# Up-projection start: operand splits and weight fetches interleaved with the first blocks' products inside the ordered section

A Trainium2 kernel in Tile, reviewed for correctness before it was run.

## The reference

~~~python
import math
import jax, jax.numpy as jnp
from jax import lax
import numpy as np
D_MODEL = 1024
BATCH = 1
SEQ = 1024
DEPTH = 1
HEAD_DIM = 64
ATTN_GROUPS = ((128, 1), (512, 4), (2048, 16))
ATTN_HEADS_PER_GROUP = 4
ATTN_HEADS = ATTN_HEADS_PER_GROUP * len(ATTN_GROUPS)
ATTN_WIDTH = ATTN_HEADS * HEAD_DIM
BAND_BLOCK = 128
RET_HEADS = 6
RET_QK_DIM = 64
RET_V_DIM = 128
RET_QK_WIDTH = RET_HEADS * RET_QK_DIM
RET_V_WIDTH = RET_HEADS * RET_V_DIM
RET_CHUNK = 128
MEM_LEN = 256
MEM_HEADS = 4
MEM_HEAD_DIM = 128
MEM_WIDTH = MEM_HEADS * MEM_HEAD_DIM
N_BRANCHES = 3
IN_WIDTH = 3 * ATTN_WIDTH + 2 * RET_QK_WIDTH + 2 * RET_V_WIDTH + MEM_WIDTH
D_FF = 2816
CONV_WIDTH = 3
ROPE_THETA = 10000.0
EPS = 1e-6
NEG_INF = -1e30
kernel_name = 'hybrid_dilated_retention_memory_encoder'
def rms_norm(x, g):
    xf = x.astype(jnp.float32)
    y = xf * lax.rsqrt(jnp.mean(xf * xf, axis=-1, keepdims=True) + EPS)
    return (y * g.astype(jnp.float32)).astype(x.dtype)
def rotary(x, pos):
    d = x.shape[-1]
    inv = ROPE_THETA ** (-jnp.arange(0, d, 2, dtype=jnp.float32) / d)
    ang = pos.astype(jnp.float32)[:, None] * inv[None, :]
    cos, sin = jnp.cos(ang), jnp.sin(ang)
    x1, x2 = jnp.split(x.astype(jnp.float32), 2, axis=-1)
    return jnp.concatenate([x1 * cos - x2 * sin, x1 * sin + x2 * cos], axis=-1).astype(x.dtype)
def _heads(t, n):
    B, S, _ = t.shape
    return t.reshape(B, S, n, -1).transpose(0, 2, 1, 3)
def _merge_heads(t):
    B, H, S, d = t.shape
    return t.transpose(0, 2, 1, 3).reshape(B, S, H * d)
def banded_attention(q, k, v, half):
    B, H, L, hd = q.shape
    nb = -(-L // BAND_BLOCK)
    Lp = nb * BAND_BLOCK
    span = BAND_BLOCK + 2 * half
    qb = jnp.pad(q, ((0, 0), (0, 0), (0, Lp - L), (0, 0))).reshape(B, H, nb, BAND_BLOCK, hd)
    pad_kv = ((0, 0), (0, 0), (half, Lp - L + half), (0, 0))
    kp = jnp.pad(k, pad_kv)
    vp = jnp.pad(v, pad_kv)
    key_idx = jnp.arange(nb)[:, None] * BAND_BLOCK + jnp.arange(span)[None, :]
    kb = jnp.take(kp, key_idx, axis=2)
    vb = jnp.take(vp, key_idx, axis=2)
    q_pos = jnp.arange(Lp).reshape(nb, BAND_BLOCK)
    k_pos = key_idx - half
    valid = ((jnp.abs(q_pos[:, :, None] - k_pos[:, None, :]) <= half)
             & (k_pos[:, None, :] >= 0) & (k_pos[:, None, :] < L))
    s = jnp.einsum('bhnqd,bhnkd->bhnqk', qb, kb).astype(jnp.float32) * (hd ** -0.5)
    s = jnp.where(valid, s, NEG_INF)
    lse = jax.nn.logsumexp(s, axis=-1)
    p = jnp.exp(s - lse[..., None]).astype(v.dtype)
    o = jnp.einsum('bhnqk,bhnkd->bhnqd', p, vb)
    o = o.reshape(B, H, Lp, hd)[:, :, :L]
    lse = lse.reshape(B, H, Lp)[:, :, :L]
    return o, lse
def dilated_group_attention(q, k, v, window, dilation):
    B, H, S, hd = q.shape
    half = window // (2 * dilation)
    L = S // dilation
    def to_residue(t):
        return t.reshape(B, H, L, dilation, hd).transpose(0, 1, 3, 2, 4).reshape(B, H * dilation, L, hd)
    o, lse = banded_attention(to_residue(q), to_residue(k), to_residue(v), half)
    o = o.reshape(B, H, dilation, L, hd).transpose(0, 1, 3, 2, 4).reshape(B, H, S, hd)
    lse = lse.reshape(B, H, dilation, L).transpose(0, 1, 3, 2).reshape(B, H, S)
    return o, lse
def dilated_attention_branch(q, k, v):
    B, _, S, _ = q.shape
    outs, lses = [], []
    for g, (window, dilation) in enumerate(ATTN_GROUPS):
        hs = slice(g * ATTN_HEADS_PER_GROUP, (g + 1) * ATTN_HEADS_PER_GROUP)
        o, lse = dilated_group_attention(q[:, hs], k[:, hs], v[:, hs], window, dilation)
        outs.append(o)
        lses.append(lse)
    alpha = jax.nn.softmax(jnp.stack(lses, axis=0), axis=0)
    y = jnp.stack(outs, axis=0) * alpha[..., None].astype(q.dtype)
    return y.transpose(1, 3, 0, 2, 4).reshape(B, S, ATTN_WIDTH)
def retention_chunkwise(q, k, v, log_gamma, include_diag):
    B, H, S, dk = q.shape
    dv = v.shape[-1]
    C = RET_CHUNK
    N = S // C
    qc = q.reshape(B, H, N, C, dk)
    kc = k.reshape(B, H, N, C, dk)
    vc = v.reshape(B, H, N, C, dv)
    idx = jnp.arange(C, dtype=jnp.float32)
    diff = idx[:, None] - idx[None, :]
    mask = diff >= 0 if include_diag else diff > 0
    decay_in = jnp.where(mask[None], jnp.exp(log_gamma[:, None, None] * jnp.where(mask, diff, 0.0)[None]), 0.0)
    s = jnp.einsum('bhncd,bhnmd->bhncm', qc, kc).astype(jnp.float32) * decay_in[None, :, None]
    inner = jnp.einsum('bhncm,bhnme->bhnce', s, vc.astype(jnp.float32))
    zeta = jnp.exp(log_gamma[:, None] * (C - 1.0 - idx)[None, :])
    kv = jnp.einsum('bhncd,bhnce->bhnde', kc.astype(jnp.float32) * zeta[None, :, None, :, None],
                    vc.astype(jnp.float32))
    chunk_decay = jnp.exp(log_gamma * C)[None, :, None, None]
    def step(state, kv_n):
        return state * chunk_decay + kv_n, state
    _, prev = lax.scan(step, jnp.zeros((B, H, dk, dv), jnp.float32), kv.transpose(2, 0, 1, 3, 4))
    prev = prev.transpose(1, 2, 0, 3, 4)
    xi = jnp.exp(log_gamma[:, None] * (idx + 1.0)[None, :])
    cross = jnp.einsum('bhncd,bhnde->bhnce', qc.astype(jnp.float32), prev) * xi[None, :, None, :, None]
    return (inner + cross).reshape(B, H, S, dv)
def retention_branch(q, k, v, gate, decay_fwd, decay_bwd, g_ret):
    lg_f = jax.nn.log_sigmoid(decay_fwd.astype(jnp.float32))
    lg_b = jax.nn.log_sigmoid(decay_bwd.astype(jnp.float32))
    y_f = retention_chunkwise(q, k, v, lg_f, True)
    flip = lambda t: jnp.flip(t, axis=2)
    y_b = flip(retention_chunkwise(flip(q), flip(k), flip(v), lg_b, False))
    y = y_f + y_b
    mu = jnp.mean(y, axis=-1, keepdims=True)
    var = jnp.mean(jnp.square(y - mu), axis=-1, keepdims=True)
    y = (y - mu) * lax.rsqrt(var + EPS)
    y = _merge_heads(y) * g_ret.astype(jnp.float32)
    return (y * jax.nn.silu(gate.astype(jnp.float32))).astype(gate.dtype)
def memory_cross_attention(q, mem_n, w_mem_kv):
    km, vm = jnp.split(mem_n @ w_mem_kv, 2, axis=-1)
    km = _heads(km, MEM_HEADS)
    vm = _heads(vm, MEM_HEADS)
    s = jnp.einsum('bhsd,bhmd->bhsm', q, km).astype(jnp.float32) * (MEM_HEAD_DIM ** -0.5)
    p = jax.nn.softmax(s, axis=-1).astype(vm.dtype)
    return _merge_heads(jnp.einsum('bhsm,bhmd->bhsd', p, vm))
def depthwise_conv(u, w, b):
    C = u.shape[-1]
    out = lax.conv_general_dilated(
        u, w[:, None, :].astype(u.dtype), window_strides=(1,),
        padding=((CONV_WIDTH // 2, CONV_WIDTH // 2),),
        dimension_numbers=('NWC', 'WIO', 'NWC'), feature_group_count=C)
    return out + b
def hybrid_layer(h, mem, g_mix, w_in, w_mem_kv, g_mem, decay_fwd, decay_bwd, g_ret,
                 w_proj_attn, w_proj_ret, w_proj_mem, w_gate, b_gate, w_out,
                 g_ffn, w_up, conv_w, conv_b, w_down):
    B, S, _ = h.shape
    pos = jnp.arange(S)
    n = rms_norm(h, g_mix)
    proj = n @ w_in
    sizes = [ATTN_WIDTH, ATTN_WIDTH, ATTN_WIDTH, RET_QK_WIDTH, RET_QK_WIDTH, RET_V_WIDTH, RET_V_WIDTH]
    cuts = []
    acc = 0
    for s_ in sizes:
        acc += s_
        cuts.append(acc)
    qa, ka, va, qr, kr, vr, gr, qm = jnp.split(proj, cuts, axis=-1)
    qa = rotary(_heads(qa, ATTN_HEADS), pos)
    ka = rotary(_heads(ka, ATTN_HEADS), pos)
    y_a = dilated_attention_branch(qa, ka, _heads(va, ATTN_HEADS))
    qr = rotary(_heads(qr, RET_HEADS), pos)
    kr = rotary(_heads(kr, RET_HEADS), pos) * (RET_QK_DIM ** -0.5)
    y_r = retention_branch(qr, kr, _heads(vr, RET_HEADS), gr, decay_fwd, decay_bwd, g_ret)
    y_m = memory_cross_attention(_heads(qm, MEM_HEADS), rms_norm(mem, g_mem), w_mem_kv)
    gates = jax.nn.sigmoid(n @ w_gate + b_gate).reshape(B, S, N_BRANCHES, D_MODEL)
    merged = (gates[:, :, 0] * (y_a @ w_proj_attn)
              + gates[:, :, 1] * (y_r @ w_proj_ret)
              + gates[:, :, 2] * (y_m @ w_proj_mem))
    h = h + merged @ w_out
    u = depthwise_conv(rms_norm(h, g_ffn) @ w_up, conv_w, conv_b)
    a, b = jnp.split(u, 2, axis=-1)
    return h + (jax.nn.silu(a) * b) @ w_down
def setup_inputs(seed: int = 0) -> dict:
    key = jax.random.key(seed)
    ks = jax.random.split(key, 24)
    f32 = jnp.float32
    def nrm(k, shape, fan_in):
        return jax.random.normal(k, shape, f32) * (fan_in ** -0.5)
    def gain(k, shape):
        return 1.0 + 0.01 * jax.random.normal(k, shape, f32)
    a = 5.0 + jnp.arange(RET_HEADS, dtype=f32)
    decay_logit = jnp.log(2.0 ** a - 1.0)
    return {
        'x': jax.random.normal(ks[0], (BATCH, SEQ, D_MODEL), f32),
        'mem': jax.random.normal(ks[1], (BATCH, MEM_LEN, D_MODEL), f32),
        'g_mix': gain(ks[2], (DEPTH, D_MODEL)),
        'w_in': nrm(ks[3], (DEPTH, D_MODEL, IN_WIDTH), D_MODEL),
        'w_mem_kv': nrm(ks[4], (DEPTH, D_MODEL, 2 * MEM_WIDTH), D_MODEL),
        'g_mem': gain(ks[5], (DEPTH, D_MODEL)),
        'ret_decay_fwd': decay_logit[None] + 0.1 * jax.random.normal(ks[6], (DEPTH, RET_HEADS), f32),
        'ret_decay_bwd': decay_logit[None] + 0.1 * jax.random.normal(ks[7], (DEPTH, RET_HEADS), f32),
        'g_ret': gain(ks[8], (DEPTH, RET_V_WIDTH)),
        'w_proj_attn': nrm(ks[9], (DEPTH, ATTN_WIDTH, D_MODEL), ATTN_WIDTH),
        'w_proj_ret': nrm(ks[10], (DEPTH, RET_V_WIDTH, D_MODEL), RET_V_WIDTH),
        'w_proj_mem': nrm(ks[11], (DEPTH, MEM_WIDTH, D_MODEL), MEM_WIDTH),
        'w_gate': nrm(ks[12], (DEPTH, D_MODEL, N_BRANCHES * D_MODEL), D_MODEL),
        'b_gate': 0.01 * jax.random.normal(ks[13], (DEPTH, N_BRANCHES * D_MODEL), f32),
        'w_out': nrm(ks[14], (DEPTH, D_MODEL, D_MODEL), D_MODEL),
        'g_ffn': gain(ks[15], (DEPTH, D_MODEL)),
        'w_up': nrm(ks[16], (DEPTH, D_MODEL, 2 * D_FF), D_MODEL),
        'conv_w': nrm(ks[17], (DEPTH, CONV_WIDTH, 2 * D_FF), CONV_WIDTH),
        'conv_b': 0.01 * jax.random.normal(ks[18], (DEPTH, 2 * D_FF), f32),
        'w_down': nrm(ks[19], (DEPTH, D_FF, D_MODEL), D_FF),
        'g_final': gain(ks[20], (D_MODEL,)),
    }
def reference(x, mem, g_mix, w_in, w_mem_kv, g_mem, ret_decay_fwd, ret_decay_bwd, g_ret,
              w_proj_attn, w_proj_ret, w_proj_mem, w_gate, b_gate, w_out,
              g_ffn, w_up, conv_w, conv_b, w_down, g_final):
    h = x
    for l in range(DEPTH):
        h = hybrid_layer(h, mem, g_mix[l], w_in[l], w_mem_kv[l], g_mem[l],
                         ret_decay_fwd[l], ret_decay_bwd[l], g_ret[l],
                         w_proj_attn[l], w_proj_ret[l], w_proj_mem[l], w_gate[l], b_gate[l], w_out[l],
                         g_ffn[l], w_up[l], conv_w[l], conv_b[l], w_down[l])
    return rms_norm(h, g_final)
_first_inputs = setup_inputs
def setup_inputs(seed=0):
    import zlib
    import numpy as np
    out = dict(_first_inputs(seed))
    spreads = {}
    factors = {'g_mix': 7.438,
     'g_mem': 25.08,
     'g_ret': 36.847,
     'b_gate': 30.552,
     'g_ffn': 38.157,
     'conv_b': 37.709,
     'g_final': 34.861}
    for name, (base, spread) in spreads.items():
        noise = np.random.default_rng([zlib.crc32(name.encode()), seed]).standard_normal(out[name].shape)
        drawn = base * np.exp(spread * noise) if base else spread * noise
        out[name] = __import__('jax').numpy.asarray(drawn.astype(out[name].dtype))
    for name, factor in factors.items():
        out[name] = (out[name] * factor).astype(out[name].dtype)
    return out
_narrow_inputs = setup_inputs
def setup_inputs(seed=0):
    out = dict(_narrow_inputs(seed))
    wider = {'g_mem': 3.2, 'g_ret': 4.75, 'g_ffn': 4.55, 'conv_b': 4.54, 'g_final': 6.64}
    for name, times in wider.items():
        mean = out[name].mean()
        out[name] = (mean + times * (out[name] - mean)).astype(out[name].dtype)
    return out
_drawn_inputs = setup_inputs
def setup_inputs(seed=0):
    import zlib
    import numpy as np
    out = dict(_drawn_inputs(seed))
    spreads = {}
    factors = {}
    for name, (base, spread) in spreads.items():
        noise = np.random.default_rng([zlib.crc32(name.encode()), seed]).standard_normal(out[name].shape)
        drawn = base * np.exp(spread * noise) if base else spread * noise
        out[name] = __import__('jax').numpy.asarray(drawn.astype(out[name].dtype))
    for name, factor in factors.items():
        out[name] = (out[name] * factor).astype(out[name].dtype)
    return out
~~~

## The kernel before

This version passed the check below.

Parts that the change does not touch are left out, as marked.

~~~python
from collections import deque
from contextlib import ExitStack, contextmanager
import numpy as np
import concourse.bass as bass
import concourse.tile as tile
from concourse import mybir
from concourse.masks import make_identity
from concourse._compat import with_exitstack
F32 = mybir.dt.float32
F32R = mybir.dt.float32r
AF = mybir.ActivationFunctionType
ALU = mybir.AluOpType
AX = mybir.AxisListType
P = 128
D = 1024
S = 1024
KT = D // P
NT = S // P
MEM = 256
DFF = 2816
NEG = -1e30
EPS = 1e-6
AH_W = 768
OFF_QA, OFF_KA, OFF_VA = 0, 768, 1536
OFF_QR, OFF_KR, OFF_VR, OFF_GR, OFF_QM = 2304, 2688, 3072, 3840, 4608
HALF = 512
GA = 6
PAIRS = [(g, s) for s in range(2) for g in range(3)]
def shape_tables():
# ... lines 30 to 33 left out
    cosT = np.tile(cos, (4, 1))
# ... lines 35 to 121 left out
def encoder_block(ctx: ExitStack, tc: tile.TileContext, x, mem, vec, w_mix, w_gate, w_pa, w_pr, w_pm,
                  w_out, w_mlp, g_final, t_rope, t_mask, t_ret, t_zeta, out):
    nc = tc.nc
    PS = bass.MemoryType.PSUM
    out = out[0]
    def pool(name, **kw):
        kw.setdefault("bufs", 1)
        return tc.tile_pool(name=name, reuse_waits="tile", **kw)
    cst = ctx.enter_context(tc.tile_pool(name="cst", bufs=1))
    dram = ctx.enter_context(tc.tile_pool(name="dram", bufs=1, space=bass.MemoryType.DRAM))
    ident = cst.tile([P, P], F32, name="ident")
    make_identity(nc, ident)
    vt = cst.tile([P, 248], F32, name="vec")
# ... lines 135 to 137 left out
    nhalf = cst.tile([P, 16], F32, name="nhalf")
    nc.gpsimd.memset(nhalf, -0.5)
    yr_d = dram.tile([768, S], F32, name="yr_d")
    ya_d = dram.tile([768, S], F32, name="ya_d")
    ym_d = dram.tile([512, S], F32, name="ym_d")
    qkv_d = dram.tile([18 * P, S], F32, name="qkv_d")
    u_d = dram.tile([6 * P, S], F32, name="u_d")
    sg_d = dram.tile([3 * D, S], F32, name="sg_d")
    def mm3(o, lh, ll, rh, rl, first, last, skip=False):
        kw = dict(skip_group_check=True) if skip else {}
        nc.tensor.matmul(o, lh, rh, start=first, stop=False, **kw)
        nc.tensor.matmul(o, lh, rl, start=False, stop=False, **kw)
        nc.tensor.matmul(o, ll, rh, start=False, stop=last, **kw)
    def hilo(hi, lo, src):
        nc.scalar.copy(hi, src)
        nc.vector.tensor_sub(lo, src, hi.bitcast(F32))
    class WStream:
# ... lines 155 to 167 left out
        def split(self, src, a, b):
            h = self.wp.tile([P, a, b], F32R, name="wh", tag="wh", bufs=self.bufs)
            l = self.wp.tile([P, a, b], F32R, name="wl", tag="wl", bufs=self.bufs)
            hilo(h, l, src)
            return h, l
        def _load(self):
            parts, alt = self.loads[len(self.raw)]
            n = sum(a * b for _, a, b in parts)
            if alt:
                t = self.alt.tile([P, n], F32, name="wraw2", tag="wraw2", bufs=2)
            else:
                t = self.rp.tile([P, n], F32, name="wraw", tag="wraw", bufs=self.raw_bufs)
# ... lines 180 to 187 left out
        def _prep(self):
# ... lines 189 to 191 left out
            self.done.append(fn(*(self.raw[i] for i in need)))
        def get(self, ahead=2, lead=1):
            i = self.i
            self.i += 1
# ... lines 196 to 205 left out
    def rstd_of(pl, ssq, n, scale, bufs=2):
        r = pl.tile([P, n], F32, name="rstd", tag="rstd", bufs=bufs)
# ... lines 208 to 210 left out
    def diag_of(pl, r, bufs):
        dg = pl.tile([P, P], F32, name="dg", tag="dg", bufs=bufs)
        nc.vector.tensor_scalar(dg, ident, r[:, 0:1], None, op0=ALU.mult)
        return dg
    def norm_of(pl, xt, scaled=None):
        ssq = pl.tile([P, 1], F32, name="ssq", tag="ssq", bufs=2)
        junk = pl.tile([P, D], mybir.dt.bfloat16, name="junk", tag="junk", bufs=1)
# ... lines 218 to 234 left out
    W = WStream(ctx.enter_context(pool("w_p")), ctx.enter_context(pool("wr_p", side="right")))
# ... lines 236 to 239 left out
    def pair_items(w, a, b):
        def x1(r1):
            return W.split(r1.rearrange("p (a b) -> p a b", b=P), 8, P)
        def x4(r2):
            return W.split(r2[:, HALF:].rearrange("p (a b) -> p a b", b=P), 4, P)
        def s13(r1, r2):
            a11, a21, a22 = r1[:, :HALF], r2[:, :HALF], r2[:, HALF:]
            add(a22, a21, a22)
            add(a21, a11, a21)
        def s24(r1, r2):
            a11, a12, a22 = r1[:, :HALF], r1[:, HALF:], r2[:, HALF:]
            add(a11, a22, a11)
# ... lines 252 to 263 left out
        return rest
    def wget():
        return W.get(ahead=4, lead=0)
    NG = 3 * KT // 2
# ... lines 268 to 275 left out
    NB = DFF // P
    NPRE = 4
# ... lines 278 to 283 left out
    def down_items():
# ... lines 285 to 289 left out
        def s21(r2, a11):
# ... lines 291 to 293 left out
            return two(r2)
        def s34(r1, r2):
            a11, a12, a21, a22 = r1[:, :HALF], r1[:, HALF:], r2[:, :HALF], r2[:, HALF:]
            add(a11, a11, a21)
# ... lines 298 to 310 left out
    def ab(name, dt=F32, shape=(P, S)):
        return ab_p.tile(list(shape), dt, name=name, tag="ab", bufs=8)
    rn = ExitStack()
    n_p = rn.enter_context(pool("n_p"))
    nTh = [n_p.tile([P, S], F32R, name=f"nTh{k}", tag="n", bufs=16) for k in range(KT)]
    nTl = [n_p.tile([P, S], F32R, name=f"nTl{k}", tag="n", bufs=16) for k in range(KT)]
    mk_s = ExitStack()
    mk_p = mk_s.enter_context(pool("mk", side="right"))
    mask = mk_p.tile([P, 7, P], F32, name="mask")
    pm = ExitStack()
    psA = pm.enter_context(pool("psA", space=PS))
    def acc():
        return psA.tile([P, HALF], F32, name="acc", tag="acc", bufs=2)
    psb = {}
    def small_ps(tag):
        return lambda: psb["pool"].tile([P, HALF], F32, name="ps" + tag, tag=tag, bufs=psb["bufs"][tag])
# ... lines 327 to 332 left out
    rope = com.tile([P, 2, S], F32, name="rope")
    rett = com.tile([P, 4, P], F32, name="rett")
    zeta = com.tile([P, 12], F32, name="zeta")
# ... lines 336 to 338 left out
    kmr = [ck.tile([P, 4, MEM], F32R, name="km" + t, tag="km" + t) for t in "hl"]
    vmr = [ck.tile([P, 2, HALF], F32R, name="vm" + t, tag="vm" + t) for t in "hl"]
# ... lines 341 to 343 left out
    xt = [ab(f"x{t}") if t < 6 else xp.tile([P, D], F32, name=f"x{t}", tag="x", bufs=2) for t in range(NT)]
# ... lines 345 to 352 left out
    mh = xp.tile([P, KT, MEM], F32R, name="mh", tag="mh")
    ml = xp.tile([P, KT, MEM], F32R, name="ml", tag="ml")
# ... lines 355 to 386 left out
    lg = com.tile([P, 18], F32, name="lg")
    nc.sync.dma_start(lg, vec[:, 230:248])
    def sm18(nm):
        return com.tile([P, 18], F32, name=nm)
# ... lines 391 to 408 left out
    gcd = com.tile([P, 6], F32, name="gcd")
# ... lines 410 to 422 left out
    def perm_out(t, dil, h):
        L = S // dil
# ... lines 425 to 428 left out
    def rotary(dst, dil=1, scale=None):
        def ev(ps, h):
            c = slice(h * HALF, (h + 1) * HALF)
            sw = com.tile([P, HALF], F32, name="sw", tag="sw", bufs=2)
            t = com.tile([P, HALF], F32, name="rt", tag="rt", bufs=1)
# ... lines 434 to 477 left out
    def dense_ret_gate(st):
        st["g"] = None
        def gev(i):
            def ev(ps, h):
                if st["g"] is None:
                    st["g"] = st["pool"].tile([P, 2, S], F32, name="g", tag="g", bufs=1)
# ... lines 484 to 486 left out
    def attn_ret(j, st, bp):
        loc = {}
        def decays():
            dt = loc["dt"] = bp.tile([P, 2, P], F32, name="dt", tag="dt")
            xi = loc["xi"] = bp.tile([P, 2, 2, P], F32, name="xi", tag="xi")
# ... lines 492 to 499 left out
            loc["kz"] = bp.tile([P, NT, 2, P], F32, name="kz", tag="kz")
            loc["st"] = [bp.tile([P, NT, P], F32, name="stt", tag="st", bufs=2) for _ in range(2)]
            loc["qx"] = [bp.tile([P, S], F32, name="qx", tag="qx", bufs=2) for _ in range(2)]
            loc["yn"] = bp.tile([P, NT, 2, P], F32, name="yn", tag="yn")
            loc["bn"] = bp.tile([P, 2 * NT, 6], F32, name="bn", tag="bn", bufs=2)
            loc["mv"] = bp.tile([P, 2, 2, 4, 2], F32, name="mv", tag="mv", bufs=2)
        def knat(b):
# ... lines 507 to 511 left out
            for i in range(2):
                for d in range(2):
# ... lines 514 to 516 left out
                    if d == 0:
                        nc.scalar.activation(o, src, AF.Copy, scale=z)
                    else:
                        nc.vector.tensor_scalar(o, src, z, None, op0=ALU.mult)
        def kv(i, b):
# ... lines 522 to 528 left out
            if b == 0:
                nc.gpsimd.memset(s_[0:64, 0, :], 0.0)
                nc.scalar.copy(s_[0:64, 1:5, :], pv[0:64])
                nc.scalar.copy(s_[64:P, 0:3, :], pv[64:P, 1:4])
            else:
                nc.gpsimd.memset(s_[64:P, 7, :], 0.0)
                nc.scalar.copy(s_[0:64, 5:8, :], pv[0:64, 0:3])
# ... lines 536 to 551 left out
        def chunk(i, b):
# ... lines 553 to 558 left out
            pr = bp.tile([P, 4, P], F32, name="pr", tag="pr", bufs=2)
            nc.vector.tensor_tensor(pr, pv, loc["dt"][:, i, None].to_broadcast([P, 4, P]), op=ALU.mult)
            loc["pr", i, b] = pr
        def chunk_y(i, b):
            pr = loc.pop(("pr", i, b))
            yp = psy()
            yv = yp.rearrange("p (n c) -> p n c", n=4)
# ... lines 566 to 581 left out
        def finish(b, i):
# ... lines 583 to 591 left out
            o = bp.tile([P, HALF], F32, name="yo", tag="yo", bufs=2)
            nc.vector.scalar_tensor_tensor(o, pt, gret[:, h:h + 1], st["g"][:, i, b * HALF:(b + 1) * HALF],
                                           op0=ALU.mult, op1=ALU.mult)
            nc.gpsimd.dma_start(yr_d[h * P:(h + 1) * P, b * HALF:(b + 1) * HALF], o)
        steps = [decays, lambda: knat(0), lambda: knat(1)]
        for i in range(2):
            steps += [lambda i=i: kv(i, 0), lambda i=i: kv(i, 1), lambda i=i: scan(i)]
            steps += [lambda i=i: (qxi(i, 0), qxi(i, 1))]
        ib = [(i, b) for b in range(2) for i in range(2)]
        def second(n):
            if n < 4:
                chunk(*ib[n])
            if n > 0:
                i, b = ib[n - 1]
                chunk_y(i, b)
                finish0(b, i)
        steps += [lambda n=n: second(n) for n in range(5)]
        return steps, [silu] + 6 * [lambda: None] + [lambda b=b, i=i: finish(b, i) for b in range(2) for i in range(2)]
    DIL = (1, 4, 16)
    def dense_attn(i):
        g, s = pairs[i]
        def one(j):
            box = {}
            def ev(ps, h):
                if h == 0:
                    box["t"] = ab("qkv"[j])
                t = box["t"]
                (copy_T(t, DIL[g]) if j == 2 else rotary(t, DIL[g]))(ps, h)
                if h == 1:
                    nc.gpsimd.dma_start(qkv_d[(3 * i + j) * P:(3 * i + j + 1) * P, :], t)
            return proj_T(ev)
        return one(0) + one(1) + one(2)
    def tiles_of(g):
        r = []
        for t in range(8):
            if g == 0:
                k0 = min(max(128 * t - 64, 0), S - 256)
                m = 2 if t == 0 else (4 if t == 7 else 0)
                r.append((128 * t, k0, 2, m))
            elif g == 1:
                r.append((128 * t, 256 * (t // 2), 2, 2 + 2 * (t % 2)))
            else:
                r.append((128 * t, 128 * t, 1, 6))
        return r
    def attn_dil(i, ap_, stats):
# ... lines 637 to 642 left out
        def begin():
# ... lines 644 to 646 left out
            loc["V"] = ap_.tile([P, 11, P], F32, name="V", tag="V")
            loc["U"] = ap_.tile([P, S], F32, name="U", tag="U")
            loc["nm"] = st_p.tile([P, 2, 8], F32, name="nm", tag="nm", bufs=6)
            loc["l"] = st_p.tile([P, 2, 8], F32, name="l", tag="l", bufs=6)
        def vnat(b):
            ps = pst()
            cs = starts[4 * b:4 * b + 4]
            for i, c in enumerate(cs):
                nc.tensor.transpose(ps[:, i * P:(i + 1) * P], st["v"][:, c:c + P], ident)
            n = len(cs)
            nc.scalar.copy(loc["V"][:, 4 * b:4 * b + n], ps[:, :n * P].rearrange("p (a b) -> p a b", a=n))
        def tile_s(u_):
# ... lines 659 to 662 left out
            sm = ap_.tile([P, 2, w], F32, name="sm", tag="sm", bufs=3)
# ... lines 664 to 680 left out
            rl = ap_.tile([P, 2], F32, name="rl", tag="rl", bufs=3)
# ... lines 682 to 685 left out
        def tile_o(u_):
            tp, i = divmod(u_, 2)
            nk = til[0][2]
            sm = loc.pop(u_)
            ps = pst()
            pv = ps[:, :2 * nk * P].rearrange("p (k t q) -> p k t q", t=2, k=nk)
# ... lines 692 to 694 left out
            pt = ap_.tile([P, nk, 2, P], F32, name="pt_s", tag="pt_s", bufs=2)
            (nc.scalar.copy if u_ % 2 else nc.vector.tensor_copy)(pt, pv)
            loc["pt", u_] = pt
        def tile_y(u_):
            tp, i = divmod(u_, 2)
            nk = til[0][2]
            pt = loc.pop(("pt", u_))
            if u_ % 4 == 0:
                loc["u"] = psu()
# ... lines 704 to 711 left out
            if u_ % 4 == 3:
                b = u_ // 4
                if dil == 1:
                    nc.scalar.copy(loc["U"][:, b * HALF:(b + 1) * HALF], u)
                else:
                    unperm(loc["U"], u, dil, b)
        def tail():
            stats[i] = (loc["nm"], loc["l"])
            nc.gpsimd.dma_start(u_d[i * P:(i + 1) * P, :], loc["U"])
        def second(t):
# ... lines 722 to 725 left out
            if t + 2 < 8:
                tile_s(t + 2)
        steps = [begin] + [lambda b=b: vnat(b) for b in range((len(starts) + 3) // 4)]
        steps += [lambda t=t: second(t) for t in range(-2, 9)] + [tail]
        return steps
    def unperm(dst, u, dil, b):
# ... lines 732 to 734 left out
    def combine(s, stats, ap_):
        loc = {}
        def lse():
# ... lines 738 to 741 left out
            loc["lse"] = ap_.tile([P, 3, 2, 8], F32, name="lse", tag="lse")
# ... lines 743 to 748 left out
        def spread(g):
            loc["w"] = []
            for b in range(2):
                W2 = ap_.tile([P, 4, 2, 64], F32, name="lw", tag="sm", bufs=3)
# ... lines 753 to 755 left out
        def bcast(g):
            L = ap_.tile([P, S], F32, name="L", tag="L", bufs=3)
            for b, W2 in enumerate(loc.pop("w")):
                ps = pst()
                for a in range(4):
                    nc.tensor.transpose(ps[:, a * P:(a + 1) * P],
                                        W2[:, a].rearrange("p a b -> p (a b)"), ident)
                if DIL[g] == 1:
                    nc.scalar.copy(L[:, b * HALF:(b + 1) * HALF], ps)
                else:
                    unperm(L, ps, DIL[g], b)
            loc["L"].append(L)
        def comb(h):
            c = slice(h * HALF, (h + 1) * HALF)
            L = [t[:, c] for t in loc["L"]]
            m = ap_.tile([P, HALF], F32, name="cm", tag="sm", bufs=3)
            z = ap_.tile([P, HALF], F32, name="cz", tag="sm", bufs=3)
# ... lines 773 to 781 left out
            for g in range(3):
# ... lines 783 to 786 left out
                (nc.gpsimd, nc.scalar)[s].dma_start(ya_d[k * P:(k + 1) * P, c], u)
        steps = [lambda g=g, f=f: f(g) for g in range(3) for f in (spread, bcast)]
        return [lse] + steps + [lambda: comb(0), lambda: comb(1)]
    def attn_mem(h, qm, cp):
        loc = {}
# ... lines 792 to 794 left out
        def tile_s(b):
# ... lines 796 to 800 left out
            ml_ = cp.tile([P, 4], F32, name="mxl", tag="mxl", bufs=3)
            mx, l = ml_[:, 0:2], ml_[:, 2:4]
            pr = cp.tile([P, 2, MEM], F32, name="pm", tag="pm", bufs=3)
# ... lines 804 to 812 left out
        def tile_o(b):
            pr = loc.pop(b)
            ps = pst()
            pv = ps.rearrange("p (k t q) -> p k t q", k=2, t=2)
# ... lines 817 to 819 left out
            ph = cp.tile([P, 2, 2 * P], F32R, name="pth", tag="pth", bufs=2)
            pl = cp.tile([P, 2, 2 * P], F32R, name="ptl", tag="ptl", bufs=2)
            hilo(ph.rearrange("p k c -> p (k c)"), pl.rearrange("p k c -> p (k c)"), ps)
            loc["p", b] = ph, pl
        def tile_y(b):
            ph, pl = loc.pop(("p", b))
            if b % 2 == 0:
                loc["u"] = psu()
# ... lines 828 to 832 left out
            if b % 2 == 1:
                o = cp.tile([P, HALF], F32, name="ymo", tag="ymo", bufs=2)
                nc.scalar.copy(o, u)
                nc.gpsimd.dma_start(ym_d[d, (b // 2) * HALF:(b // 2 + 1) * HALF], o)
        def step(b):
# ... lines 838 to 841 left out
            if b + 2 < 4:
                tile_s(b + 2)
        return [lambda b=b: step(b) for b in range(-2, 5)]
    def gate_steps(p, box, bank):
        cols = (2 * p, 2 * p + 1)
        L, R = slice(0, HALF), slice(HALF, S)
# ... lines 848 to 851 left out
        def s0():
            loc["A"], loc["ua"] = bank(), ab("ua")
            prod(loc["A"], box["x1"], 0, B11)
            if "late" in box:
                box.pop("late")()
            wget()
        def s1():
            loc["C"] = bank()
            prod(loc["C"], box.pop("x1"), 1, B21)
            nc.scalar.copy(loc["ua"][:, L], loc["A"])
            wget()
            box["x3"] = wget()
        def s2():
            D_ = loc["D"] = bank()
            prod(D_, box.pop("x4"), 0, T4)
            add(loc["ua"][:, L], loc["ua"][:, L], loc.pop("C"))
            box["x2"] = wget()
        def s3():
            prod(loc["A"], box["x3"], 0, T2, first=False)
            loc["ub"] = ab("ub")
            nc.scalar.copy(loc["ub"][:, L], loc.pop("D"))
        def s4():
            loc["B"] = bank()
            prod(loc["B"], box["x2"], 1, T1)
            nc.scalar.copy(loc["ua"][:, R], loc["A"])
        def s5():
            prod(loc["A"], box.pop("x2"), 0, T3, first=False)
            nc.scalar.copy(loc["ub"][:, R], loc["B"])
            if p < NG - 1:
                box["x1"] = wget()
        def s6():
            prod(loc["B"], box.pop("x3"), 1, B22, first=False)
            ua, ub, A, B = (loc.pop(q) for q in ("ua", "ub", "A", "B"))
            nc.vector.scalar_tensor_tensor(ub[:, R], A, -1.0, ub[:, R], op0=ALU.mult, op1=ALU.subtract)
            nc.vector.tensor_sub(ub[:, L], ub[:, L], A)
            if p < NG - 1:
                box["x4"] = wget()
            def late():
                add(ua[:, R], ua[:, R], B)
# ... lines 891 to 899 left out
    def y_part(r):
        a, b = (y_p.tile([P, S], F32R, name=t, tag="y", bufs=12) for t in ("yh", "yl"))
        hilo(a, b, r)
        return a, b
    qms = [(qk_tile("q", F32R), qk_tile("k", F32R)) for h in range(2)]
# ... lines 905 to 910 left out
    qms += [[cp.tile([P, S], F32R, name="qm" + t, tag="qm" + t, bufs=2) for t in "hl"] for h in range(2)]
# ... lines 912 to 923 left out
    for j in range(3):
        de = (dense_ret_qk(j + 1, rst[j + 1]) + dense_ret_v(j + 1, rst[j + 1]) if j < 2
              else dense_attn(0))
        de, rest = (de, []) if j < 2 else (de[:2], de[2:])
        de = de + dense_ret_gate(rst[j])
        main, late = attn_ret(j, rst[j], bp)
# ... lines 930 to 933 left out
    KP = KT // 2
# ... lines 935 to 937 left out
    T4, T2, T3 = ([[T_p.tile([P, HALF], F32R, name=f"{n}{q}{k}") for q in "hl"] for k in range(KP)]
                  for n in ("t4", "t2", "t3"))
    L_, R_ = slice(0, HALF), slice(HALF, S)
    B11, B21 = ([(nTh[k][:, L_], nTl[k][:, L_]) for k in ks] for ks in (range(KP), range(KP, KT)))
    T1, B22 = ([(nTh[k][:, R_], nTl[k][:, R_]) for k in ks] for ks in (range(KP), range(KP, KT)))
    t1 = {}
    def raw_n(k):
        r = ab("nr")
        add(r, nTh[k].bitcast(F32), nTl[k].bitcast(F32))
        return r
    def sums_of(k):
        loc = {}
        def a():
            loc["a"], loc["b"] = raw_n(k), raw_n(k + KP)
        def b():
            if k % 2 == 0:
                t1["t"] = ab("t1")
            t1[k] = t1["t"][:, (k % 2) * HALF:(k % 2 + 1) * HALF]
            b11, b12, b22 = loc["a"][:, L_], loc["a"][:, R_], loc["b"][:, R_]
            sub(t1[k], b11, b12)
            sub(b12, b22, b12)
            stt(b11, b12, -1.0, b11, op0=ALU.mult, op1=ALU.subtract)
            hilo(*T3[k], b12)
        def c():
            b11, b21 = loc["a"][:, L_], loc["b"][:, L_]
            add(b21, b11, b21)
            hilo(*T2[k], b11)
            hilo(*T4[k], b21)
        return [a, b, c]
    run(merge(sum((dense_attn(i) for i in range(1, len(pairs))), []), sum((sums_of(k) for k in range(KP)), [])))
    box = {"x1": wget(), "x4": wget()}
    pm.close()
    gs = ExitStack()
# ... lines 971 to 974 left out
    def prod(ps, w, at, op, first=True):
        wh, wl = w
        for k, (h, l) in enumerate(op):
            q = 4 * at + k
            mm3(ps, wh[:, q], wl[:, q], h, l, first and k == 0, k == KP - 1, skip=True)
    stats = {}
    for k in range(KP):
        hilo(*T1[k], t1[k])
    gates = sum((gate_steps(p, box, lambda: psW.tile([P, HALF], F32, name="w", tag="w", bufs=4))
                 for p in range(NG)), [])
    b0, b1, b2 = (b for b, _, _ in order)
    y_r = {}
    def y_load(bi, ks):
        for k in ks:
            y_r[bi, k] = y_raw(bi, k)
    run(merge(gates[:-4], sum((attn_dil(i, ap_, stats) for i in range(len(pairs))), [])))
    y_load(b0, range(3))
    run(gates[-4:])
# ... lines 993 to 996 left out
    def y_split(bi, kt):
        y_load(bi, [k for k in range(kt) if (bi, k) not in y_r])
        y_hl[bi] = list(zip(*[y_part(y_r.pop((bi, k))) for k in range(kt)]))
    y_split(b0, order[0][2])
    box.pop("late")()
    gs.close()
    psG = pg.enter_context(pool("psG", space=PS))
    psb.update(pool=psG, bufs={"t": 2})
    cb_p = pg.enter_context(pool("cb_p", side="right"))
    mg = [n_p.tile([P, S], F32, name=f"mg{k}", tag="n", bufs=16) for k in range(KT - 1)] + [ab("mg")]
    mgh, mgl = [], []
    def proj_steps(bi, kt):
# ... lines 1009 to 1011 left out
        def one(c):
# ... lines 1013 to 1016 left out
            ps = [psG.tile([P, HALF], F32, name="accg", tag="accg", bufs=6) for h in range(2)]
# ... lines 1018 to 1021 left out
            if bi == order[2][0]:
                for r in (mgh, mgl):
                    r.append(n_p.tile([P, S], F32R, name=f"mg{c}", tag="n", bufs=16))
            for h in range(2):
                cs = slice(h * HALF, (h + 1) * HALF)
                m = mg[c][:, cs]
                if bi == order[0][0]:
                    nc.vector.tensor_mul(m, ps[h], sg[:, cs])
                else:
                    nc.vector.tensor_mul(sg[:, cs], ps[h], sg[:, cs])
                    nc.vector.tensor_add(m, m, sg[:, cs])
                if bi == order[2][0]:
                    hilo(mgh[c][:, cs], mgl[c][:, cs], m)
        return [begin] + [lambda c=c: one(c) for c in range(KT)]
    s0, s1, s2 = (proj_steps(bi, kt) for bi, _, kt in order)
    run(merge(s0, combine(0, stats, cb_p) + combine(1, stats, cb_p)))
# ... lines 1038 to 1047 left out
    ssq = cst.tile([P, NT, 4], F32, name="ssq")
    h_d = dram.tile([S, D], F32, name="h_d")
    g_d = dram.tile([DFF, S], F32, name="g_d")
    def row(name):
        return row_p.tile([P, S], F32, name=name, tag="row", bufs=12)
    def pto():
        return psO.tile([P, HALF], F32, name="pto", tag="pto", bufs=4)
    def sn(name):
        return sn_p.tile([P, HALF], F32, name=name, tag="sn", bufs=4)
    def ops(pl, name):
        return [[pl.tile([P, HALF], F32R, name=f"{name}{q}{k}") for q in "hl"] for k in range(KP)]
    def pair(name):
        t = ab(name, F32R)
        return t[:, :HALF], t[:, HALF:]
    B11, B21 = ([pair(f"{q}{k}") for k in range(KP)] for q in ("b11", "b21"))
    h_t = {}
    def load_h(ts):
# ... lines 1065 to 1067 left out
    def out_half(hf, todo):
# ... lines 1069 to 1071 left out
        for c in range(4):
            ws = (W.get(), W.get())
            tiles = {}
            def out_part(t, ks):
                if t not in tiles:
                    tiles[t] = psO.tile([P, 256], F32, name="pso", tag="pso", bufs=4)
# ... lines 1078 to 1081 left out
            for t in ts:
                if c == 0 and hf == 0:
# ... lines 1084 to 1086 left out
                    out_part(t, range(KT - 2, KT))
                else:
                    out_part(t, range(KT))
                    run(todo[:1])
                    del todo[:1]
                ps = tiles.pop(t)
                hc = h_t[t][:, 256 * c:256 * (c + 1)]
                nc.vector.tensor_add(hc, hc, ps)
                junk = cst.tile([P, 256], mybir.dt.bfloat16, name="junk", tag="junk")
                nc.scalar.activation(junk, hc, AF.Square, accum_out=ssq[:, t, c:c + 1])
                if c == 3:
                    r = cst.tile([P, 1], F32, name="hss", tag="hss", bufs=2)
# ... lines 1099 to 1101 left out
        return rs
    raw = []
    def norm_T(k, hf, rs, rows, alloc):
        if k % 4 == 0:
# ... lines 1106 to 1113 left out
        if hf == 0:
            raw.append(row(f"n2r{k}"))
            h, l = (B11 if k < KP else B21)[k % KP]
            nc.scalar.activation(h, pt, AF.Copy, scale=gffn[:, k:k + 1])
            nc.vector.scalar_tensor_tensor(l, pt, gffn[:, k:k + 1], h.bitcast(F32), op0=ALU.mult, op1=ALU.subtract)
        nc.scalar.activation(raw[k][:, hf * HALF:(hf + 1) * HALF], pt, AF.Copy, scale=gffn[:, k:k + 1])
    rs, rows1, rows2 = out_half(0, []), [], []
    rs = out_half(1, [lambda k=k, rs=rs: norm_T(k, 0, rs, rows1, pto) for k in range(KT)])
    po.close()
    rn.close()
    psF = ctx.enter_context(pool("psF", space=PS))
    def bank():
        return psF.tile([P, HALF], F32, name="ps", tag="ps", bufs=8)
    copy = nc.scalar.copy
    @contextmanager
    def in_order():
        traced = nc.cur_bb.bb.instructions
        n = len(traced)
        yield
        dep = mybir.DependencyInfo(mybir.DependencyClass.NoSync, mybir.DependencyReason.DATA)
        last_of = {}
        for i in traced[n:]:
            if i.engine in (nc.tensor.engine, nc.vector.engine, nc.scalar.engine):
                p = last_of.get(i.engine)
                if p is not None:
                    tc.add_manual_dep(i, p, dep, reason="in_order")
                last_of[i.engine] = i.name
    conv_q = deque()
    def fill(n):
        for _ in range(min(n, len(conv_q))):
            conv_q.popleft()()
    def taps(col, u, t, i):
        if i == 0:
            nc.vector.scalar_tensor_tensor(t[:, 1:S], u[:, 0:S - 1], cw[0][:, col:col + 1], t[:, 1:S],
                                           op0=ALU.mult, op1=ALU.add)
        else:
            nc.vector.scalar_tensor_tensor(t[:, 0:S - 1], u[:, 1:S], cw[2][:, col:col + 1], t[:, 0:S - 1],
                                           op0=ALU.mult, op1=ALU.add)
    def conv_steps(b, ua, ub):
        box = {}
        def begin():
            for q, col, u in (("a", b, ua), ("b", NB + b, ub)):
                t = box[q] = row("cv")
                nc.scalar.activation(t, u, AF.Identity, bias=cb[:, col:col + 1], scale=cw[1][:, col:col + 1])
            taps(b, ua, box["a"], 0)
        def a2():
            taps(b, ua, box["a"], 1)
        def b1():
            nc.scalar.activation(box["a"], box["a"], AF.Silu)
            taps(NB + b, ub, box["b"], 0)
        def b2():
            taps(NB + b, ub, box["b"], 1)
        def end():
            o = box["b"]
            nc.vector.tensor_mul(o, box["a"], o)
            nc.gpsimd.dma_start(g_d[b * P:(b + 1) * P, :], o)
        return [begin, a2, b1, b2, end]
    def start_up(b, x1, mid1=lambda: None, mid2=lambda: None):
        st = {"b": b, "A": bank(), "ua": row("ua")}
        prod(st["A"], x1, 0, B11)
        mid1()
        C = bank()
        prod(C, x1, 1, B21)
        s1 = sn("s1")
        copy(s1, st["A"])
        mid2()
        st["C"] = (s1, C)
        return st
    def c11(st):
        add(st["ua"][:, :HALF], *st.pop("C"))
    def p4(st, x4):
        D_ = bank()
        prod(D_, x4, 0, T4)
        st["D"] = D_
    def finish_up(st, x3, x2, next1=None, next4=None, n=(2, 2, 1)):
        A = st["A"]
        prod(A, x3, 0, T2, first=False)
        s4 = sn("p4")
        copy(s4, st.pop("D"))
        fill(n[0])
        B = st["B"] = bank()
        prod(B, x2, 1, T1)
        st["u2"] = sn("u2")
        copy(st["u2"], A)
        fill(n[1])
        prod(A, x2, 0, T3, first=False)
        s5 = sn("p5")
        copy(s5, B)
        r1 = next1() if next1 else None
        fill(n[2])
        prod(B, x3, 1, B22, first=False)
        ub = row("ub")
        nc.vector.scalar_tensor_tensor(ub[:, HALF:], A, -1.0, s5, op0=ALU.mult, op1=ALU.subtract)
        r4 = next4() if next4 else None
        sub(ub[:, :HALF], s4, A)
        st["ub"] = ub
        return r1, r4
    def finish_first(st, x3, x2, x4):
        A, B = st["A"], bank()
        st["B"], st["u2"] = B, sn("u2")
        prod(B, x3, 1, B22)
        ub = st["ub"] = row("ub")
        copy(ub[:, HALF:], B)
        prod(A, x3, 0, T2, first=False)
        copy(st["u2"], A)
        prod(B, x2, 1, T1, first=False)
        sub(ub[:, HALF:], ub[:, HALF:], B)
        prod(A, x2, 0, T3, first=False)
        sub(ub[:, HALF:], ub[:, HALF:], A)
        p4(st, x4)
        copy(ub[:, :HALF], st.pop("D"))
        sub(ub[:, :HALF], ub[:, :HALF], A)
    def c12(st):
        add(st["ua"][:, HALF:], st.pop("u2"), st.pop("B"))
        conv_q.extend(conv_steps(st["b"], st.pop("ua"), st.pop("ub")))
    nb_s = ExitStack()
    nb_p = nb_s.enter_context(pool("nb_p"))
    T2, T1, T3, B22, T4 = (ops(nb_p, q) for q in ("t2", "t1", "t3", "b22", "t4"))
    w1 = wget()
    pre = []
    for b in range(NPRE):
        x1 = w1
        w1 = wget() if b + 1 < NPRE else None
        pre.append(start_up(b, x1))
        c11(pre[b])
        if b == 0:
            for k in range(KP):
                norm_T(k, 1, rs, rows2, bank)
        if b == 1:
            for k in range(KP, KT):
                norm_T(k, 1, rs, rows2, bank)
        if b == NPRE - 2:
            w4 = wget()
    wget()
    wget()
    w3, w2 = wget(), wget()
    for k in range(KP):
        hilo(*B22[k], raw[k + KP][:, HALF:])
    t1 = []
    for k in range(KP):
        b11, b12, b22 = raw[k][:, :HALF], raw[k][:, HALF:], raw[k + KP][:, HALF:]
        t1.append(sn("t1"))
        sub(t1[k], b11, b12)
        sub(b12, b22, b12)
        stt(b11, b12, -1.0, b11, op0=ALU.mult, op1=ALU.subtract)
        hilo(*T2[k], b11)
    for k in range(KP):
        hilo(*T1[k], t1[k])
    for k in range(KP):
        hilo(*T3[k], raw[k][:, HALF:])
    for k in range(KP):
        b11, b21 = raw[k][:, :HALF], raw[k + KP][:, :HALF]
        add(b21, b11, b21)
        hilo(*T4[k], b21)
    def next_rest():
        r = wget()
        wget()
        wget()
        return r, wget(), wget()
    with in_order():
        st = None
        for b in range(NPRE):
            if b:
                w4, w3, w2 = next_rest()
                p4(pre[b], w4)
                c12(st)
            st = pre[b]
            last = b == NPRE - 1
            if b == 0:
                finish_first(st, w3, w2, w4)
                continue
            w1, w4 = finish_up(st, w3, w2, n=(0, 0, 0), next1=wget if last else None,
                               next4=wget if last else None)
        for b in range(NPRE, NB):
            prev = st
            st = start_up(b, w1, lambda: (c12(prev), wget()), lambda: wget())
            w3 = wget()
            p4(st, w4)
            c11(st)
            w2 = wget()
            if b == NB - 1:
                break
            w1, w4 = finish_up(st, w3, w2, next1=wget, next4=wget, n=(2, 2, 3 if len(conv_q) > 10 else 2))
    last, w32 = st, (w3, w2)
    NK = NB // 2
    g_t = []
    def load_g(n):
        for _ in range(n):
            b = len(g_t)
            g_t.append(ab(f"g{b}") if b < 4 else gb_p.tile([P, S], F32, name=f"g{b}"))
            nc.gpsimd.dma_start(g_t[b], g_d[b * P:(b + 1) * P, :])
    load_g(4)
    finish_up(last, *w32, n=(3, 3, 3))
    c12(last)
    nb_s.close()
    gb_p = ctx.enter_context(pool("gb_p"))
    W.alt = gb_p
    load_g(NB - 4 - 2)
    hr = [row(f"hr{t}") for t in range(NT)]
    for t in range(NT):
        nc.gpsimd.dma_start(hr[t], h_d[t * P:(t + 1) * P, :])
    gfin = row("gfin")
    nc.gpsimd.dma_start(gfin, bass.AP(tensor=g_final.tensor, offset=g_final.offset, ap=[[0, P], [1, D]]))
    def t_op(src):
        h, l = pair("th")
        hilo(h, l, src)
        return h, l
    def t_ops(p, kp):
        b11, b12, b21, b22 = (g_t[2 * kp + i][:, j * HALF:(j + 1) * HALF] for i in range(2) for j in range(2))
        if p == 0:
            r = t_op(b11), t_op(b21)
            sub(b11, b11, b12)
            return r
        if p == 1:
            t2 = sn("t2")
            stt(t2, b11, -1.0, b22, op0=ALU.mult, op1=ALU.subtract)
            r = t_op(t2), t_op(b11)
            add(b21, t2, b21)
            return r
        if p == 2:
            sub(b12, b22, b12)
            return t_op(b12), t_op(b22)
        return t_op(b21),
    L, R = slice(0, HALF), slice(HALF, D)
    TP = NT // 2
    todo = [(p, kp) for p in range(4) for kp in range(NK)]
    ready = {}
    def prep(i):
        if i < len(todo) and todo[i] not in ready:
            ready[todo[i]] = t_ops(*todo[i])
    def tile_mm(ps, t, op, w, at, first, last_):
        (h, l), (wh, wl) = op, w
        mm3(ps, h[:, t * P:(t + 1) * P], l[:, t * P:(t + 1) * P], wh[:, at], wl[:, at], first, last_, skip=True)
    part = cst.tile([P, 2, NT], F32, name="part")
    def square(t, c, i):
        junk = cst.tile([P, HALF], mybir.dt.bfloat16, name="junk2", tag="junk2")
# ... lines 1350 to 1361 left out
    def after_a(p, tp):
# ... lines 1363 to 1365 left out
        elif p == 1:
            add(v[:, L], v[:, L], a)
        else:
            sub(u[:, R], u[:, R], a)
            sub(v[:, R], v[:, R], a)
    def after_b(p, tp):
# ... lines 1372 to 1374 left out
        elif p == 1:
            sub(v[:, R], v[:, R], b)
        else:
            add(v[:, L], v[:, L], b)
    prep(0)
    A = [bank() for _ in range(TP)]
    for p in range(3):
        if p < 2:
            B = [bank() for _ in range(TP)]
        for kp in range(NK):
            w = W.get()
            prep(p * NK + kp + 1)
            if p == 0 and kp == 0:
                fill(len(conv_q))
                load_g(2)
            oa, ob = ready.pop((p, kp))
            end = kp == NK - 1
            for tp in range(TP):
# ... lines 1393 to 1401 left out
        if p == 0:
            early = [lambda t=t: (square(t, L, 0), gain(t, L)) for t in range(TP)]
        if p == 1:
            run(early)
    late = [q for t in range(TP, NT) for q in (
        lambda t=t: (square(t, L, 0), square(t, R, 1)), lambda t=t: (gain(t, L), gain(t, R)), lambda t=t: final(t))]
    A = [bank() for _ in range(TP)]
    tail = 3
# ... lines 1410 to 1414 left out
    for kp in range(NK - tail):
        w = weights(kp)
        prep(3 * NK + kp + 1)
        op, = ready.pop((3, kp))
        for tp in range(TP):
            tile_mm(A[tp], tp, op, w, kp % 2, kp == 0, False)
# ... lines 1421 to 1431 left out
_OUTS = [((1, 1024, 1024), 'float32')]
def kernel(**inputs):
# ... lines 1434 to 1440 left out
    for name, a in lay_out({n: _np.asarray(v) for n, v in inputs.items()}).items():
        arrays[f"in_{name}_dram"] = a
        args.append(nc.dram_tensor(f"in_{name}_dram", a.shape, _mybir.dt.from_np(a.dtype), kind="ExternalInput").ap())
    for i, (shape, dtype) in enumerate(_OUTS):
        dt = _mybir.dt.from_np(_np.dtype(dtype))
        args.append(nc.dram_tensor(f"out_{i}_dram", shape, dt, kind="ExternalOutput").ap())
    with _tile.TileContext(nc) as tc:
        encoder_block(tc, *args)
    r = _run(nc, [arrays], core_ids=[0])
    got = tuple(r.results[0][f"out_{i}_dram"] for i in range(len(_OUTS)))
    return got[0]
~~~

## The change

The change spreads the work that precedes the first feed-forward blocks among their matmuls, so that TensorE does not wait for it. The hi/lo splits of `T1`, `T3` and `T4` become `make_t1`, `make_t3` and `make_t4`, run between the products of `finish_first`. The weight fetches of the following block are passed as `ahead` steps into `finish_first` and `finish_up`, and handed on through the `wn` dictionary. The convolution steps are also drained more evenly, with one per slot in the first blocks and two per slot afterwards.

~~~diff
--- before.py
+++ after.py
@@ -1184,13 +1184,14 @@
     def p4(st, x4):
         D_ = bank()
         prod(D_, x4, 0, T4)
         st["D"] = D_
-    def finish_up(st, x3, x2, next1=None, next4=None, n=(2, 2, 1)):
+    def finish_up(st, x3, x2, ahead=3 * (lambda: None,), n=(2, 2, 1)):
         A = st["A"]
         prod(A, x3, 0, T2, first=False)
         s4 = sn("p4")
         copy(s4, st.pop("D"))
+        ahead[0]()
         fill(n[0])
         B = st["B"] = bank()
         prod(B, x2, 1, T1)
         st["u2"] = sn("u2")
@@ -1198,31 +1199,36 @@
         fill(n[1])
         prod(A, x2, 0, T3, first=False)
         s5 = sn("p5")
         copy(s5, B)
-        r1 = next1() if next1 else None
+        ahead[1]()
         fill(n[2])
         prod(B, x3, 1, B22, first=False)
         ub = row("ub")
         nc.vector.scalar_tensor_tensor(ub[:, HALF:], A, -1.0, s5, op0=ALU.mult, op1=ALU.subtract)
-        r4 = next4() if next4 else None
+        ahead[2]()
         sub(ub[:, :HALF], s4, A)
         st["ub"] = ub
-        return r1, r4
-    def finish_first(st, x3, x2, x4):
+    def finish_first(st, x3, x2, x4, make, ahead):
         A, B = st["A"], bank()
         st["B"], st["u2"] = B, sn("u2")
         prod(B, x3, 1, B22)
         ub = st["ub"] = row("ub")
         copy(ub[:, HALF:], B)
+        make[0]()
         prod(A, x3, 0, T2, first=False)
         copy(st["u2"], A)
+        make[1]()
         prod(B, x2, 1, T1, first=False)
         sub(ub[:, HALF:], ub[:, HALF:], B)
+        make[2]()
         prod(A, x2, 0, T3, first=False)
         sub(ub[:, HALF:], ub[:, HALF:], A)
+        ahead[0]()
         p4(st, x4)
         copy(ub[:, :HALF], st.pop("D"))
+        ahead[1]()
+        ahead[2]()
         sub(ub[:, :HALF], ub[:, :HALF], A)
     def c12(st):
         add(st["ua"][:, HALF:], st.pop("u2"), st.pop("B"))
         conv_q.extend(conv_steps(st["b"], st.pop("ua"), st.pop("ub")))
@@ -1256,45 +1262,47 @@
         sub(t1[k], b11, b12)
         sub(b12, b22, b12)
         stt(b11, b12, -1.0, b11, op0=ALU.mult, op1=ALU.subtract)
         hilo(*T2[k], b11)
-    for k in range(KP):
-        hilo(*T1[k], t1[k])
-    for k in range(KP):
-        hilo(*T3[k], raw[k][:, HALF:])
-    for k in range(KP):
-        b11, b21 = raw[k][:, :HALF], raw[k + KP][:, :HALF]
-        add(b21, b11, b21)
-        hilo(*T4[k], b21)
-    def next_rest():
-        r = wget()
-        wget()
-        wget()
-        return r, wget(), wget()
+    def make_t1():
+        for k in range(KP):
+            hilo(*T1[k], t1[k])
+    def make_t3():
+        for k in range(KP):
+            hilo(*T3[k], raw[k][:, HALF:])
+    def make_t4():
+        for k in range(KP):
+            b11, b21 = raw[k][:, :HALF], raw[k + KP][:, :HALF]
+            add(b21, b11, b21)
+            hilo(*T4[k], b21)
+    wn = {}
+    def put(*names):
+        def f():
+            for q in names:
+                r = wget()
+                if q:
+                    wn[q] = r
+        return f
+    begun = put(4, None, None), put(3), put(2)
+    fresh = (lambda: None), put(1), put(4)
     with in_order():
-        st = None
-        for b in range(NPRE):
-            if b:
-                w4, w3, w2 = next_rest()
-                p4(pre[b], w4)
-                c12(st)
+        finish_first(pre[0], w3, w2, w4, (make_t1, make_t3, make_t4), begun)
+        st = pre[0]
+        for b in range(1, NPRE):
+            p4(pre[b], wn.pop(4))
+            c12(st)
             st = pre[b]
-            last = b == NPRE - 1
-            if b == 0:
-                finish_first(st, w3, w2, w4)
-                continue
-            w1, w4 = finish_up(st, w3, w2, n=(0, 0, 0), next1=wget if last else None,
-                               next4=wget if last else None)
+            finish_up(st, wn.pop(3), wn.pop(2), begun if b < NPRE - 1 else fresh, n=(1, 1, 1))
         for b in range(NPRE, NB):
             prev = st
-            st = start_up(b, w1, lambda: (c12(prev), wget()), lambda: wget())
+            st = start_up(b, wn.pop(1), lambda: (c12(prev), wget()), lambda: wget())
             w3 = wget()
-            p4(st, w4)
+            p4(st, wn.pop(4))
             c11(st)
             w2 = wget()
             if b == NB - 1:
                 break
-            w1, w4 = finish_up(st, w3, w2, next1=wget, next4=wget, n=(2, 2, 3 if len(conv_q) > 10 else 2))
+            finish_up(st, w3, w2, fresh, n=(2, 2, 2))
     last, w32 = st, (w3, w2)
     NK = NB // 2
     g_t = []
     def load_g(n):
~~~

## The check

The check is the build for the chip, then a run in the instruction-level simulator with its race detector on. The run must end, and the outputs must be finite and agree with the reference within bounds. The ways it can end:

A. it passes
B. a data race: two accesses to the same memory (SBUF, PSUM or DRAM) that nothing orders, a PSUM bank conflict among them
C. a semaphore race: a wait that different increments can meet, or an increment or clear that is not ordered with a wait and can change what the wait sees
D. deadlock or hang: instructions wait on each other for ever, whether the build finds the cycle, the simulator stops, or the run times out
E. NaN or inf turns up in an output or on the way
F. wrong values: finite, but they differ from the reference by more than the check allows
G. a read of memory that was never written or still holds another tile's data, or an access out of bounds
H. the build refuses the kernel: no space, an operand or instruction that the hardware rules do not allow, or a check of the builder such as low-precision accumulation
I. the chip stops the program with an error

## The review, before the run

**Weight order.** The stream yields x1, x4, two in-place sums, x3, x2 per block, with the four x1 of the pre-pass taken first. `begun = put(4, None, None), put(3), put(2)` takes five items in that order. `fresh` takes x1 and x4 of the next block, and the main loop takes the other four. Each `wn.pop` is evaluated before the call that refills its key. Safe.

**Values.** `make_t1` precedes the product with `T1`, `make_t3` the one with `T3`, and `make_t4` precedes `p4`. The `T2` and `B22` splits remain ahead of the block. `make_t4` overwrites the left half of `raw[k + KP]`, which nothing later reads. Arithmetic is unchanged.

**PSUM.** Four `A` banks, `B`, `D` and the next `D` make 7 of 8. Tile orders the copy of `B` and the later accumulation into it. Safe.

**Tag `sn`, 4 slots.** `t1[0..3]` fill it. `u2` is first written by `copy(st["u2"], A)`, after `make_t1` has read all four. Safe, though only because of that order.

**Weight slots.** In `finish_up`, x4 of the next block is split while x3 and x2 are held, so `wh` and `wl` need three slots each. The old code did not strictly need three there. The count is in lines not shown, so this stays a small doubt.

**Convolution queue.** Three pops against five pushes in blocks 1 to 3 leave 6 steps. Adding 5 gives 11, and 6 pops per trip then shrink the backlog. Rows stay under 12 there.

**Tag `row`, 12 slots: the least trusted place.** The tiles alive when `finish_first` starts are:
- 8 rows from `raw.append(row(f"n2r{k}"))`, all written by `norm_T`;
- 4 rows from `"ua": row("ua")`, one per pre-pass block with `NPRE = 4`, all written by `c11(pre[b])`. They stay alive until `c12` has written their right half and the convolution has read them.

That is 12 of 12. `ub = st["ub"] = row("ub")` is the thirteenth, and its first write is `copy(ub[:, HALF:], B)` on ScalarE. It needs a row to be released.

No `ua` can be released first: `ua_0` still has to be written by `c12(st)` and read by `conv_steps`, both traced later. The `raw` rows are now held as follows:
- `raw[0..3]` are read by `hilo(*T3[k], raw[k][:, HALF:])` in `make_t3`, and again by the add in `make_t4`.
- `raw[4..7]` are read and written in `make_t4` by `add(b21, b11, b21)` and `hilo(*T4[k], b21)`.

Every one of the eight therefore has a pending reader that is `nc.scalar.copy(hi, src)`, traced after the copy into `ub`. `in_order` adds `tc.add_manual_dep(i, p, dep, ...)` between consecutive ScalarE instructions. The chain is: copy into `ub`, the `T1` copies, copy into `u2`, the `T3` copies, the `T4` copies.

The copy into `ub` waits for a row. That row waits for a `T3` or `T4` copy on ScalarE, and that copy waits, by the manual dependency, for the copy into `ub`. This is a cycle with no other exit.

Before the change the same thirteenth row was asked for, but all splits were traced ahead of `with in_order():`. They did not depend on the chain, so the rows came free. Moving `make_t3` and `make_t4` behind the first write of `ub` closes the cycle. Outside `in_order` the scheduler could have run the splits first; inside it cannot.

The scheduler should find no runnable ScalarE instruction and report the deadlock at build. Running the splits before the first write of `ub`, or giving the tag enough extra rows, would remove this cycle.

Races are unlikely, since Tile makes the semaphores and the manual edges only add order.

Chances: A 8%, B 1%, C 1%, D 84%, E 1%, F 2%, G 1%, H 2%, I 0%.

Forecast: D

## The result

The version deadlocked.

~~~text
DeadlockException: Deadlock detected!
Tile ub_10766 (needed by I-10767, InstTensorCopy from kernel.py::1216) is waiting for a slot of tag 'row' of pool 'row_p' (bufs=12); all of that tag's slots are held by n2r0_9892, n2r1_9929, n2r2_9966, n2r3_10003, n2r4_10060, n2r5_10097, n2r6_10134, n2r7_10171, ua_10509, ua_10575, ua_10641, ua_10675.
Tile wraw_10841 (needed by I-10842, InstDMACopy from kernel.py::182) is waiting for a slot of tag 'wraw' (without tag= or offset=, a tile's tag is its name) of pool 'wr_p' (bufs=3); all of that tag's slots are held by wraw_10704, wraw_10706, wraw_10839.
If the tiles on a line above must be live at the same time, raise bufs= for their tag or give some of them another tag.
  line 1455, in kernel: with _tile.TileContext(nc) as tc:
~~~

## The repair

A later version passed the same check. Against the failing version:

~~~diff
--- before.py
+++ after.py
@@ -268,19 +268,19 @@
     for g in range(NG):
         pair_items(w_gate, 2 * g, 2 * g + 1)(False)
     for bi, wp_, kt in order:
         for c in range(KT):
             W.plain(chunk_spec(wp_, c, kt))
     for _ in range(2):
         for i in range(8):
             W.plain(chunk_spec(w_out, i, 4))
     NB = DFF // P
-    NPRE = 4
+    NPRE = 3
     up_items = lambda b: pair_items(w_mlp, 2 * b, 2 * b + 1)
     rests = [up_items(b) for b in range(NPRE)]
     for b, q in enumerate(rests):
         q(b > 0)
     for b in range(NPRE, NB):
         up_items(b)(False)
     def down_items():
         nk = NB // 2
         def d(kp, c, j0=0, j1=2):
~~~

## Why

**The fault.** Three things meet in tag `row`, which has 12 slots: the full tag, the place of `copy(ub[:, HALF:], B)` in `finish_first`, and the manual order laid down by `in_order`.

**The count at the first write of `ub`.**
- `raw.append(row(f"n2r{k}"))` gives eight rows.
- `"ua": row("ua")` in `start_up` gives one row per trip of the pre-pass, four with `NPRE = 4`, each first written by `c11(pre[b])`.
- Together they take 12 of 12, so `ub = st["ub"] = row("ub")` is the thirteenth.

The tool lists exactly these holders: `n2r0_9892` to `n2r7_10171` and four `ua` tiles. Counting down from the hunk header puts `copy(ub[:, HALF:], B)` at line 1216, the line the message names for I-10767.

**Why no holder lets go.** In code order the waiter, the copy into `ub`, comes first. The calls that would release the rows come after it.
- `raw[0..3]` are still read by `hilo(*T3[k], raw[k][:, HALF:])` in `make_t3`, and again in `make_t4`.
- `raw[4..7]` are still read by `hilo(*T4[k], b21)` in `make_t4`.
- Block 0's `ua` still waits for its right half in `c12(st)`, and the other three for theirs in later trips. The convolution then reads them.

Each `hilo` starts with `nc.scalar.copy(hi, src)`, and `copy` is also `nc.scalar.copy`. `in_order` ties each ScalarE instruction to the one traced before it. So the `T3` and `T4` copies wait for the copy into `ub`, that copy waits for a row, and a row comes free only after those copies.

In the version before, the `T1`, `T3` and `T4` splits were traced ahead of `with in_order():`. The thirteenth row was needed there too, but the `raw` rows could be released without it.

**The second line of the message.** `wraw_10841` waits for a slot held by `wraw_10704`, `wraw_10706` and `wraw_10839`. By number, two holders precede `ub_10766`, and the third holder and the waiter follow it. The likely reading is that weight loads ran ahead and stalled because the operations that use up the raw weights sit behind the blocked chain. The lines that release these tiles are partly left out, so this is inferred. The later version with `NPRE = 3` passed, so no such wait is left there that cannot end.

**The repair.** Its one changed line is `NPRE = 3`. The pre-pass then makes three `ua` rows, so 8 + 3 = 11 are held and `ub` takes the twelfth with no release needed. The copy runs and the chain moves on through `make_t1`, `make_t3` and `make_t4`, which frees the eight `raw` rows. The next request for `row` comes from `conv_steps` through `fill` in the following block, traced after those splits. Block 3 simply moves into the main loop.

This cures the cycle rather than hiding it, with no spare row at that point. The parts of the failing change that play no role in the `row` cycle are the `wn` and `put` hand-over and the new `fill` counts: `conv_q` is still empty when `ub` is first written.

**Not settled.** One more buffer for `row` should also break this cycle, as the tool's hint suggests. Whether it fits in SBUF is not shown; not run. The cost in time of a shorter pre-pass is not shown either.

## On a chip

No program reaches the chip: the exception is raised at `with _tile.TileContext(nc) as tc:`, while Tile is still scheduling and handing out slots. The circular wait is nevertheless real in the order the code demands and not a checker's over-caution, since 13 live rows cannot sit in 12 slots. This rests on the tool message and the code.

## The review in hindsight

The review was right. The deciding step was to count the rows alive at the first write of `ub` (eight `raw`, four `ua`) and then to ask, for each holder, which accesses are still pending, on which engine they run and where they are traced. Noting that every `raw` row still had a pending `nc.scalar.copy(hi, src)` behind the copy into `ub`, in a chain forced by `tc.add_manual_dep(i, p, dep, reason="in_order")`, closed the cycle. The comparison with the old order explained why the same thirteenth row was harmless before.

The review did not foresee the wait on `wraw`. Its weight doubt concerned `wh` and `wl`, and the lines that would have linked the loads to the chain are largely left out. It named two ways out: splits before the first write of `ub`, or extra rows. The actual repair took a third, one `ua` fewer.

## What to carry to other kernels

When work is moved into a section whose instructions are tied in traced order, count the live tiles of each tag at every first write inside it. If the tag is full, check whether the remaining accesses of some holder can all run before that write; if each holder still has an access tied behind the write, the order closes a cycle. A full tag that was safe while the scheduler could run the releasing reads first may stop being safe once those reads are pinned. Holding one tile fewer across the section can be enough to fix it, as the repair shows.
